# A change to a kernel

A Trainium2 kernel in raw Bass. Each change is traced through the code before it is run; then its result is given, and at the end why.

## The inputs

From the reference program:

~~~python
D_MODEL = 1024
BATCH = 1
SEQ = 256
DEPTH = 2
DEC_BATCH = 8
DEC_SEQ = 8
PAST_LEN = 1024
PAGE_SIZE = 128
HEAD_DIM = 64
ATTN_W = D_MODEL // 2
N_Q_HEADS = ATTN_W // HEAD_DIM
N_KV_HEADS = N_Q_HEADS // 4
Q_GROUP = N_Q_HEADS // N_KV_HEADS
KV_W = N_KV_HEADS * HEAD_DIM
WINDOW = 128
BLOCK = 128
ROT_DIM = HEAD_DIM // 4
ROPE_THETA = 500000.0
SSM_W = D_MODEL - ATTN_W
SSM_GROUP_CH = 16
N_SSM_GROUPS = SSM_W // SSM_GROUP_CH
SSM_STATE = 64
DT_MIN = 1e-3
DT_MAX = 1e-1
MIX_W = ATTN_W + SSM_W
IN_W = ATTN_W + 2 * KV_W + ATTN_W + 2 * SSM_W
SPLIT_IDX = (ATTN_W, ATTN_W + KV_W, ATTN_W + 2 * KV_W, 2 * ATTN_W + 2 * KV_W,
             2 * ATTN_W + 2 * KV_W + SSM_W)
EPS = 1e-6
NEG_INF = -1e30
kernel_name = "hymba_swa_sink_s5_adaln_step"
~~~

The reference program's inputs, by name, type and shape:

~~~text
x_prompt: float32 [1, 256, 1024]
x_sample: float32 [8, 8, 1024]
cache_k: float32 [2, 8, 128, 2, 64]
cache_v: float32 [2, 8, 128, 2, 64]
state_ssm_re: float32 [2, 8, 32, 64]
state_ssm_im: float32 [2, 8, 32, 64]
c_prompt: float32 [1, 1024]
c_sample: float32 [8, 1024]
norm_g: float32 [2, 1024]
w_ada: float32 [2, 1024, 3072]
b_ada: float32 [2, 3072]
w_in: float32 [2, 1024, 2304]
attn_sinks: float32 [2, 8]
ssm_a_re: float32 [2, 32, 64]
ssm_a_im: float32 [2, 32, 64]
ssm_log_dt: float32 [2, 32]
ssm_b_re: float32 [2, 32, 64, 16]
ssm_b_im: float32 [2, 32, 64, 16]
ssm_c_re: float32 [2, 32, 16, 64]
ssm_c_im: float32 [2, 32, 16, 64]
ssm_d: float32 [2, 32, 16]
w_glu: float32 [2, 512, 512]
b_glu: float32 [2, 512]
w_out: float32 [2, 1024, 1024]
final_g: float32 [1024]
~~~

## The kernel

This version passes the check below. Parts that the changes do not touch are left out, as marked.

~~~python
from contextlib import ExitStack
import numpy as np
import concourse.bass as bass
from concourse import mybir
from concourse.alu_op_type import AluOpType as ALU
F32 = mybir.dt.float32
F32R = mybir.dt.float32r
ACT = mybir.ActivationFunctionType
AX = mybir.AxisListType
P = 128
D = 1024
KT = D // P
DEPTH = 2
SEQ = 256
NB = 8
T = 8
NS = NB * T
TOK = SEQ + NS
J = TOK // T
JP = SEQ // T
PAD = 16
NPAIR = 2 * J + PAD
HD = 64
NQ = 4
KV = 2
WIN = 128
COL_K, COL_V, COL_ZA, COL_U, COL_ZS = 512, 640, 768, 1280, 1792
NI = 16
GC = 16
NST = 64
G = 2 * NI
MT = 4
# ... lines 33 to 35 left out
CT = 1 + NB
SCALE = HD ** -0.5
ROT = HD // 4
GELU_A = 0.044715
GELU_B = 0.7978845608028654
TWO_PI = 6.283185307179586
PI_1, PI_2 = 6.28125, 0.0019350051879882812
# ... lines 43 to 50 stand in the diff
                                          4 * DEPTH * KT + 2 * DEPTH * MT, 4 * DEPTH * KT + 2 * DEPTH * MT + KT)
AC = 512
ADA_SS, ADA_GATE = (0, 2, 1, 3), (4, 5)
AROW = 32
DENSE = ([f"u{m}" for m in range(4)] + [f"q{m}" for m in range(4)] + ["k", "v"]
         + [f"za{m}" for m in range(4)] + [f"zs{m}" for m in range(4)]
# ... lines 57 to 84 left out
TURNED_AFTER = ({"u3": (0, 1, 2, 3), "q0": (4, 5), "q1": (6,), "q2": (7,)},
                {"out7": (0, 1, 2, 3), "rms": (4, 5), "u1": (6, 7)})
# ... lines 87 to 89 left out
def work_jobs():
    jobs = [(0, "cT")] + [(0, f"xT{k}") for k in range(4)] + [(0, "rowsT")] + [(0, f"xT{k}") for k in range(4, KT)]
    for l in range(DEPTH):
        ahead = l + 1 < DEPTH
# ... lines 94 to 109 stand in the diff
                                  "sc10", "sc11", "sc12", "sc13", "ss0", "ss1", "at4", "state")]
        if ahead:
            jobs.append((l + 1, "at2"))
        jobs += [(l, x) for x in ("PT0", "PT1", "PT2", "PT3", "at5", "PT4", "PT5", "PTc", "PTn", "pv0", "pv1", "pvs")]
        if ahead:
            jobs.append((l + 1, "at3"))
    return jobs + [(DEPTH, job) for job in LAST_JOBS]
def constants():
    c = np.zeros((P, C_END), np.float32)
    c[:, C_ID:C_ID + P] = np.eye(P, dtype=np.float32)
    half = ROT // 2
# ... lines 121 to 134 stand in the diff
    b4, t = r // 32, r % T
    for half_b in range(2):
        m = np.full((P, WIN + NS), NEG, np.float32)
        m[:, :WIN][np.arange(WIN)[None, :] >= t[:, None]] = 0.0
        col = np.arange(NS)
        m[:, WIN:][(col[None, :] // T == (half_b * 4 + b4)[:, None]) & (col[None, :] % T <= t[:, None])] = 0.0
        c[:, C_MS + half_b * (WIN + NS):C_MS + (half_b + 1) * (WIN + NS)] = m
    for i in range(NQ):
        c[i, C_SEL:C_SEL + P] = (r // T % NQ == i)
    return c
class Ring:
# ... lines 146 to 152 left out
    def bank(self, l, job):
        return self.banks[self._at(l, job)[0]]
    def room(self, l, job):
        b, k = self._at(l, job)
        return self._emptied[b], k
    def ready(self, l, job):
        b, k = self._at(l, job)
        return self._filled[b], k + 1
    def taken(self, l, job):
        b, k = self._at(l, job)
        return self._emptied[b], k + 1
    def filled(self, l, job):
        return self._filled[self._at(l, job)[0]]
    def emptied(self, l, job):
        return self._emptied[self._at(l, job)[0]]
class Steps:
    def __init__(self, eng, sem):
        self.eng, self.sem, self.n = eng, sem, 0
    def add(self, ins):
        self.n += 1
        ins.then_inc(self.sem, 1)
    def wait(self):
        self.eng.wait_ge(self.sem, self.n)
    def restart(self):
        if self.n:
            self.wait()
# ... lines 179 to 200 left out
def build(nc, a, out):
    ctx = ExitStack()
    with ctx:
        def sb(name, shape, dt=F32):
            return ctx.enter_context(nc.sbuf_tensor(name, shape, dt))
        def sem(name):
            return ctx.enter_context(nc.semaphore(name))
# ... lines 208 to 215 stand in the diff
        w_lo = sb("w_lo", [P, HL, D], F32R)
# ... lines 217 to 224 stand in the diff
        rstd = sb("rstd", [P, 3, 4])
        u_sb = sb("u_sb", [P, MT, T, J])
# ... lines 227 to 241 left out
        WB = R2[:, :].rearrange("p (n r i q) -> p n r i q", n=4, r=2, i=4)
        PT = R2[:, 0:3072].rearrange("p (n v q) -> p n v q", n=3, v=KV)
# ... lines 244 to 246 left out
        kc = R3[:, 0:1024].rearrange("p (b d) -> p b d", b=NB)
        h0 = R3[:, 1024:1024 + 2 * P].rearrange("p (r q) -> p r q", r=2)
# ... lines 249 to 255 left out
        coef = sb("coef", [P, DEPTH, 2, NI])
        Bsb = sb("Bsb", [P, DEPTH, 2, NI, GC])
# ... lines 258 to 272 stand in the diff
        for n in range(1, 4):
# ... lines 274 to 280 stand in the diff
            return (ga if k < MT else gs)[:, k % MT, :]
        small = sb("small", [P, DEPTH, S_END])
# ... lines 283 to 287 left out
        warm = sb("warm", [P, 1])
        sm = sb("sm", [P, 3, 5, 8])
# ... lines 290 to 296 stand in the diff
        Bbar = sb("Bbar", [P, 2, NI, GC])
        Asd = sb("Asd", [P, 2, NI, T + 1])
        Cdif = sb("Cdif", [P, NI, GC])
        crow = R3[0:CT, 0:D]
        cexp = R3[0:CT, D:2 * D]
# ... lines 302 to 304 left out
        sel = R1[0:NQ, 330:330 + P]
        sinkc = R1[0:NQ, 320:324]
# ... lines 307 to 338 left out
        rest_in, bbar_ready, sinks_turned = sem("rest_in"), sem("bbar_ready"), sem("sinks_turned")
# ... lines 340 to 344 left out
        proj = Ring(banks[0:2], [sem(f"proj_filled{b}") for b in range(2)],
                    [sem(f"proj_emptied{b}") for b in range(2)], proj_jobs())
        ada = Ring(banks[2:3], [sem("ada_filled")], [sem("ada_emptied")], ADA_JOBS)
        work = Ring(banks[3:8], [sem(f"work_filled{b}") for b in range(5)],
                    [sem(f"work_emptied{b}") for b in range(5)], work_jobs())
# ... lines 350 to 352 left out
            return y_dram[16 * h:16 * h + 16, :, t, :].rearrange("g c j -> c g j")
        def scaled_at(l, k):
# ... lines 355 to 360 stand in the diff
        hblk_zero = sem("hblk_zero")
# ... lines 362 to 372 left out
        mod_ready = sem("mod_ready")
# ... lines 374 to 379 stand in the diff
        y1_ready, y_sq, y_arg, y_tanh = sem("y1_ready"), sem("y_sq"), sem("y_arg"), sem("y_tanh")
# ... lines 381 to 385 left out
        def _(sp):
            def ada_rows(l, kind, m):
                c0, r0 = (ADA_SS if kind == "ss" else ADA_GATE)[m // 4] * AC, m % 4 * 2 * P
                return a["w_ada"][l, r0:r0 + 2 * P, c0:c0 + AC].rearrange("(k p) c -> p k c", p=P)
            def load(l, unit):
# ... lines 391 to 398 left out
                elif kind in ("q", "za"):
                    for kv in reversed(range(KV)):
                        c0 = (0 if kind == "q" else COL_ZA) + kv * NQ * HD + m * HD
                        src = a["w_in"][l, :, c0:c0 + HD].rearrange("(k p) c -> p k c", p=P)
                        sp.dma_start(tiles[:, :, kv * HD:(kv + 1) * HD], src).then_inc(landed, 16)
# ... lines 404 to 407 left out
                elif kind == "glu":
                    src = a["w_glu"][l, :, m * 2 * P:(m + 1) * 2 * P].rearrange("(k p) c -> p k c", p=P)
                    sp.dma_start(dst.rearrange("p (k c) -> p k c", k=MT), src).then_inc(landed, 16)
                else:
                    for kv in range(KV):
                        r0 = kv * NQ * HD
                        src = a["w_out"][l, r0:r0 + NQ * HD, m * P:(m + 1) * P].rearrange("(k p) c -> p k c", p=HD)
                        sp.dma_start(tiles[kv * HD:(kv + 1) * HD, 0:MT, :], src).then_inc(landed, 16)
                    src = a["w_out"][l, MT * P:, m * P:(m + 1) * P].rearrange("(k p) c -> p k c", p=P)
                    sp.dma_start(tiles[:, MT:KT, :], src).then_inc(landed, 16)
            def caches(l):
# ... lines 419 to 422 left out
                for r, name in enumerate(("state_ssm_re", "state_ssm_im")):
                    src = a[name][own].rearrange("o b (i h) p -> (o b i) (h p)", h=2)
                    sp.dma_start(h0[:, r, :], src).then_inc(h0_in, 16)
# ... lines 426 to 429 left out
            def skew(l, s):
                if s == SKEW_AT[l].count(None):
                    sp.wait_ge(zeros_set, 5)
                    sp.wait_ge(*work.taken(l, "K0"))
# ... lines 434 to 537 left out
        def _(pe):
            def mm(out_, lhsT, rhs, start, stop, free=False):
                return nc.tensor.matmul(out_, lhsT, rhs, start=start, stop=stop, skip_group_check=free)
# ... lines 541 to 562 left out
            def turn_inputs_B():
                pe.wait_ge(b_in, 16 * 2)
                for n in range(2):
                    b = proj.bank(0, f"BT{n}")
                    for c in range(8):
                        src = Braw[:, n * 8 + c:2048:GC]
# ... lines 569 to 579 left out
            def turn_sinks():
                b = ada.bank(0, "sinks")
                pe.wait_ge(sinks_in, 48)
                pe.wait_ge(*ada.room(0, "sinks"))
                mm(b[:, 0:DEPTH * KV], sel, sinkc, True, True).then_inc(sinks_turned, 1)
            def first_squares():
                pe.wait_ge(*work.room(0, "rms"))
# ... lines 587 to 591 left out
                    o, toks = work.bank(0, "rms")[rows, tile:tile + 1], slice(t0, t0 + rows.stop - rows.start)
# ... lines 593 to 595 left out
                ins.then_inc(work.filled(0, "rms"), 1)
            def sum_squares(l, job, layers):
                pe.wait_ge(*work.room(l, job))
# ... lines 599 to 606 left out
                ins.then_inc(work.filled(l, job), 1)
            def spread_root(l):
                pe.wait_ge(rstd_done, l + 1)
                pe.wait_ge(*work.room(l, "rb"))
                for tile, rows in enumerate((P, P, NS)):
                    ins = mm(work.bank(l, "rb")[:, tile * P:tile * P + rows],
                             rstd[0:rows, 0, tile:tile + 1].to_broadcast([rows, P]), ident[0:rows, 0:rows], True, True)
                ins.then_inc(work.filled(l, "rb"), 1)
            def modulation(l, unit):
                kind, m = unit.rstrip("0123456789"), int(unit.lstrip("abcdefghijklmnopqrstuvwxyz"))
                x, n = (0 if kind == "ss" else 4) + m // 4, m % 4
                if n == 0:
                    pe.wait_ge(*ada.room(l, f"am{x}"))
                b = ada.bank(l, f"am{x}")
                src = place(l, unit)
# ... lines 622 to 627 left out
            def turn_modulation(l, x):
                pe.wait_ge(*ada.taken(l, f"am{x}"))
                pe.wait_ge(*work.room(l, f"at{x}"))
# ... lines 631 to 633 left out
                ins.then_inc(work.filled(l, f"at{x}"), 1)
            def modulations(l, unit):
                for after, own, x in QUADS[l]:
                    if after == unit:
                        for mod_unit in chunk_units(x):
                            modulation(own, mod_unit)
# ... lines 640 to 645 left out
            def project(l, job):
                o = proj.bank(l, job)[:, 0:TOK]
                pe.wait_ge(hi_done, l * len(DENSE) + DENSE.index(job) + 1)
                pe.wait_ge(*proj.room(l, job))
                for k in range(KT):
                    ins = hi_passes(o, job, k, slice(k * P, (k + 1) * P), k, k == 0)
                ins.then_inc(hi_used, 1)
                pe.wait_ge(used_of(l, job), uses_at(l, job))
                for k in range(KT):
                    ins = lo_pass(o, job, k, slice(k * P, (k + 1) * P), k, k == KT - 1)
                ins.then_inc(proj.filled(l, job), 1)
            def project_two(l, jobs, tiles, together):
                for job, k in [(job, k) for k in tiles for job in jobs] if together else \
                        [(job, k) for job in jobs for k in tiles]:
                    if k == 0:
                        pe.wait_ge(used_of(l, job), uses_at(l, job))
                        pe.wait_ge(*proj.room(l, job))
                    if together or job == jobs[0]:
# ... lines 664 to 666 left out
                    if k == KT - 1:
                        ins.then_inc(hi_used, 1)
# ... lines 669 to 681 stand in the diff
                pe.wait_ge(wb_ready, l * 8 + n + 1)
                b = work.bank(l, job)
                for i in range(4):
                    ins = nc.tensor.transpose(b[:, i * P:(i + 1) * P], WB[:, q, r, i, :], ident)
                ins.then_inc(work.filled(l, job), 1)
            def values(l):
                pe.wait_ge(*proj.taken(l, "v"))
# ... lines 689 to 695 stand in the diff
                    pe.wait_ge(*work.taken(0, "cT"))
                    for m in range(2):
# ... lines 698 to 721 left out
                else:
                    for n in TURNED_AFTER[l]["out7"]:
                        turn_B(l, n)
                    sum_squares(l, "rms", l + 1)
                    for n in TURNED_AFTER[l]["rms"]:
# ... lines 727 to 731 left out
                for m in range(2, 4):
                    project(l, f"u{m}")
                for n in TURNED_AFTER[l].get("u3", ()):
                    turn_B(l, n)
# ... lines 736 to 743 stand in the diff
                        pe.wait_ge(h0_in, l * 32 + 32)
                        pe.wait_ge(*work.room(l, "h0"))
                        for r in range(2):
                            ins = nc.tensor.transpose(work.bank(l, "h0")[:, r * P:(r + 1) * P], h0[:, r, :], ident)
                        ins.then_inc(work.filled(l, "h0"), 1)
# ... lines 749 to 751 left out
                for n in range(8):
                    job, r, q = f"S{n}", n % 2, n // 2
                    pe.wait_ge(*work.room(l, job))
# ... lines 755 to 759 left out
                    ins.then_inc(work.filled(l, job), 1)
                pe.wait_ge(cache_in, l * 16 + 16)
                for n in range(2):
                    pe.wait_ge(*work.room(l, f"kcT{n}"))
                    for q in range(4):
                        ins = nc.tensor.transpose(work.bank(l, f"kcT{n}")[:, q * P:(q + 1) * P], kc[:, n * 4 + q, :], ident)
                    ins.then_inc(work.filled(l, f"kcT{n}"), 1)
                def kernels():
                    pe.wait_ge(g_ready, l + 1)
                    pe.wait_ge(blocks_set, 2)
                    pe.wait_ge(*work.room(l, "K0"))
                    for n in range(4):
                        for r in range(2):
                            for q in range(4):
                                i = 4 * q + n
                                ins = mm(work.bank(l, "K0")[q * 2 * GC:(q + 1) * 2 * GC, n * P:(n + 1) * P],
# ... lines 776 to 787 stand in the diff
                project(l, "za0")
                modulations(l, "za0")
# ... lines 790 to 803 stand in the diff
                    pe.wait_ge(*work.room(l, job))
                    for i in range(NQ):
                        ins = mm(work.bank(l, job)[:, i * P:(i + 1) * P], qT[rows, i, 0:P], kT[rows, 0:P], True, True)
                    ins.then_inc(work.filled(l, job), 1)
                def carried(n):
                    pe.wait_ge(*work.room(l, f"y{n}"))
                    for q in range(4):
                        i = 4 * n + q
                        for r in range(2):
                            at = 1280 + (r * NI + i) * 2 * J
                            mm(work.bank(l, f"y{n}")[:, q * NPAIR:(q + 1) * NPAIR],
                               Gm[:, r, i, 1:T + 1].rearrange("p t c -> p (t c)"), R1[:, at:at + NPAIR],
                               r == 0 and q == 0, False, True)
                def local(n):
# ... lines 818 to 825 left out
                    ins.then_inc(work.filled(l, f"y{n}"), 1)
# ... lines 827 to 836 left out
                for kv in range(KV):
                    rows = slice(kv * HD, (kv + 1) * HD)
                    for n in range(2):
                        job = f"sc1{2 * kv + n}"
                        pe.wait_ge(*work.room(l, job))
# ... lines 842 to 844 left out
                        ins.then_inc(work.filled(l, job), 1)
                for kv in range(KV):
                    rows = slice(kv * HD, (kv + 1) * HD)
                    job = f"ss{kv}"
                    pe.wait_ge(*work.room(l, job))
                    pe.wait_ge(*work.taken(l, "kcT0"))
                    pe.wait_ge(*work.taken(l, "kcT1"))
# ... lines 852 to 859 left out
                    ins.then_inc(work.filled(l, job), 1)
                turn_modulation(l, 4)
                pe.wait_ge(*work.room(l, "state"))
# ... lines 863 to 869 left out
                ins.then_inc(work.filled(l, "state"), 1)
                pe.wait_ge(*work.taken(l, "vT"))
# ... lines 872 to 876 left out
                def turn_probabilities(tiles):
                    for n in tiles:
                        pe.wait_ge(p_ready, l * 3 + (1 if n < 2 else 2))
                        job, kv = f"PT{n}", n % 2
                        pe.wait_ge(*work.room(l, job))
                        for i in range(NQ):
                            src = P0[:, kv, i, :] if n < 2 else P1[:, kv, i, (n // 2 - 1) * P:(n // 2) * P]
                            ins = nc.tensor.transpose(work.bank(l, job)[:, i * P:(i + 1) * P], src, ident)
                        ins.then_inc(work.filled(l, job), 1)
                turn_probabilities(range(4))
                for m in range(4):
# ... lines 888 to 890 left out
                    pe.wait_ge(*proj.room(l, f"glu{m}"))
# ... lines 892 to 986 left out
        def _(act):
# ... lines 988 to 998 left out
            def inputs_B():
                for n in range(2):
                    act.wait_ge(*proj.ready(0, f"BT{n}"))
                    src = proj.bank(0, f"BT{n}")[:, :].rearrange("p (c w) -> p w c", c=8)
# ... lines 1003 to 1009 left out
            def inputs_C():
                for n in range(4):
                    l, r = n // 2, n % 2
                    act.wait_ge(*work.ready(0, f"CT{n}"))
                    for h in range(2):
                        rows = slice(h * NST, (h + 1) * NST)
                        src = work.bank(0, f"CT{n}")[rows, :].rearrange("p (i h c) -> p i h c", h=2, c=GC)[:, :, h, :]
                        ins = fn(Csb[rows, l, r], src, ACT.Copy, scale=(-1.0 if r else 1.0))
                        if h == 1:
                            ins.then_inc(work.emptied(0, f"CT{n}"), 1)
                        else:
                            step.add(ins)
                step.wait()
# ... lines 1023 to 1031 left out
            def hi_part(l, n):
                unit = DENSE[n]
                act.wait_ge(loaded_of(l, unit), loads_at(l, unit))
                if n >= HL or l:
                    act.wait_ge(hi_used, l * len(DENSE) + n - HL + 1)
                fn(w_hi[:, n % HL, :], place(l, unit), ACT.Copy).then_inc(hi_done, 1)
# ... lines 1038 to 1041 left out
            def modulation_rows(l, x):
                unit = f"ss{4 * x + 3}" if x < 4 else f"gate{4 * x - 13}"
                act.wait_ge(used_of(l, unit), uses_at(l, unit))
                n = AM_JOBS.index((l, f"am{x}"))
                if n:
                    before, job = AM_JOBS[n - 1]
                    act.wait_ge(*work.ready(before, f"at{job[2:]}"))
                fn(arow_of(l, x), ada.bank(l, f"am{x}")[:, :], ACT.Copy).then_inc(ada.emptied(l, f"am{x}"), 1)
# ... lines 1050 to 1052 left out
            for l in range(DEPTH):
                step.restart()
                def turned_B(n):
                    act.wait_ge(*work.ready(l, f"WB{n}"))
                    src = work.bank(l, f"WB{n}")[:, :].rearrange("p (i q) -> p i q", i=4)
                    fn(WB[:, n // 2, n % 2], src, ACT.Copy)\
                        .then_inc(work.emptied(l, f"WB{n}"), 1)
# ... lines 1060 to 1071 left out
                for k in range(KT):
                    if l == 0 and k in (2, 4):
                        modulation_rows(0, 2 if k == 2 else 3)
                    if k % 4 == 0:
                        act.wait_ge(ts_done, l * 2 + k // 4 + 1)
                        fn(h_hi[:, k:k + 4, SEQ:TOK], (ga, gs)[k // 4][:, :, SEQ:TOK], ACT.Copy).then_inc(hhs_done, 1)
                    act.wait_ge(mod_ready, (2 if k < 4 else 4) if l == 0 else l * 6 + 4)
                    act.wait_ge(*scaled_at(l, k))
                    fn(h_hi[:, k, 0:SEQ], xn(k)[:, 0:SEQ], ACT.Identity, bias=mod[:, k, 0:1]).then_inc(hhi_done, 1)
                for m in range(4):
                    act.wait_ge(*proj.ready(l, f"u{m}"))
                    fn(u_sb[:, m], proj.bank(l, f"u{m}")[:, 0:TOK].rearrange("p (j t) -> p t j", t=T), ACT.Copy)\
                        .then_inc(proj.emptied(l, f"u{m}"), 1)
# ... lines 1085 to 1088 left out
                    if (l, m) == (0, 1):
# ... lines 1090 to 1092 left out
                        for h in range(2):
                            rows = slice(h * NST, (h + 1) * NST)
                            fn(Bblk[rows, :, :, h, :], Bbar[rows], ACT.Copy).then_inc(blocks_set, 1)
                    for n in TURNED_AFTER[l].get(f"u{m}", ()):
# ... lines 1097 to 1105 stand in the diff
                    raw_rows(m, f"q{m}")
                    hi_part(l, 6 + m)
# ... lines 1108 to 1114 left out
                for n in range(8):
                    job, r, q = f"S{n}", n % 2, n // 2
                    act.wait_ge(*work.ready(l, job))
                    for h in range(2):
                        rows = slice(h * NST, (h + 1) * NST)
                        src = work.bank(l, job)[rows, 0:4 * NPAIR].rearrange(
                            "p (i x) -> p i x", i=4)[:, :, h * J:(h + 1) * J]
                        ins = fn(Ssb[rows, r, 4 * q:4 * q + 4, :], src, ACT.Copy)
                        if h == 1:
                            ins.then_inc(work.emptied(l, job), 1)
                        else:
                            step.add(ins)
                for n in range(2):
                    act.wait_ge(*work.ready(l, f"kcT{n}"))
                    fn(kcT[:, 4 * n:4 * n + 4, :], work.bank(l, f"kcT{n}")[:, :].rearrange("p (b w) -> p b w", b=4),
                       ACT.Copy).then_inc(work.emptied(l, f"kcT{n}"), 1)
                def kernel_rows():
                        act.wait_ge(*work.ready(l, "K0"))
                        for q in range(4):
                            ins = fn(Ksb[0:2 * GC, 4 * q:4 * q + 4, :],
                                     work.bank(l, "K0")[q * 2 * GC:(q + 1) * 2 * GC, :].rearrange("p (n x) -> p n x", n=4),
                                     ACT.Copy)
                            if q == 3:
                                ins.then_inc(work.emptied(l, "K0"), 1)
                            else:
                                step.add(ins)
# ... lines 1141 to 1146 stand in the diff
                hi_part(l, 11)
                act.wait_ge(*work.ready(l, "vT"))
                step.add(fn(vtok[:, 0:2, :], work.bank(l, "vT")[:, 0:2 * P].rearrange("p (n q) -> p n q", n=2), ACT.Copy))
                fn(vtok[0:NS, 2, :], work.bank(l, "vT")[0:NS, 2 * P:3 * P], ACT.Copy).then_inc(work.emptied(l, "vT"), 1)
                def gate(n, job):
                    act.wait_ge(*proj.ready(l, job))
                    if n >= 2:
                        before = f"za{n - 2}" if n - 2 < 4 else f"zs{n - 6}"
                        act.wait_ge(*proj.taken(l, before))
                    fn(ez[:, n % 2, :], proj.bank(l, job)[:, 0:TOK], ACT.Tanh, scale=0.5).then_inc(gate_tanh, 1)
# ... lines 1157 to 1159 left out
                for m in range(2):
                    gate(m, f"za{m}")
                    if m == 0 and l + 1 < DEPTH:
                        modulation_rows(l + 1, 1)
                    hi_part(l, 12 + m)
                    if m == 0:
                        act.wait_ge(zeros_set, 5)
                        act.wait_ge(*work.taken(l, "K0"))
                        for s in range(SKEW_AT[l].count(None)):
# ... lines 1169 to 1174 stand in the diff
                step.wait()
                act.wait_ge(*work.taken(l, "ktok"))
                for prompt, sample, src, new in ((out[2], out[6], ktok, 1), (out[3], out[7], vtok, 2)):
                    act.dma_start(prompt[own].rearrange("o b w v d -> (o b w) (v d)"), src[:, new - 1, :])\
# ... lines 1179 to 1189 stand in the diff
                    for v in heads:
                        for i in range(n):
# ... lines 1192 to 1194 left out
                    if KV - 1 in heads:
                        fn(sm[:, g, 3, 0:KV * n], sm[:, g, 3, 0:KV * n], ACT.Exp).then_inc(p_exp, 1)
                act.wait_ge(fin_ready, l + 1)
                for h in range(2):
                    for n in (2 * h, 2 * h + 1):
                        act.wait_ge(*work.ready(l, f"y{n}"))
                        src = work.bank(l, f"y{n}")[:, 0:4 * NPAIR].rearrange("p (q x) -> p q x", q=4)[:, :, 0:2 * J]
                        fn(Ysb[:, 8 * n:8 * n + 8, :].rearrange("p (q h) j -> p q (h j)", h=2), src, ACT.Copy)\
                            .then_inc(work.emptied(l, f"y{n}"), 1)
# ... lines 1204 to 1216 left out
                def gelu_hi(m):
                    act.wait_ge(yg_ready, l * MT + m + 1)
                    fn(h_hi[:, MT + m, :], yg[:, m, :], ACT.Copy, scale=0.5).then_inc(yghi, 1)
                def turned_probabilities(n):
                    act.wait_ge(*work.ready(l, f"PT{n}"))
                    fn(PT[:, n // 2, n % 2, :], work.bank(l, f"PT{n}")[:, :], ACT.Copy)\
                        .then_inc(work.emptied(l, f"PT{n}"), 1)
# ... lines 1224 to 1227 left out
                fn(stage[0:NI, 2:4, :], work.bank(l, "state")[0:NI, 2 * P:4 * P].rearrange("p (r q) -> p r q", r=2),
                   ACT.Copy).then_inc(work.emptied(l, "state"), 1)
# ... lines 1230 to 1257 left out
                for pair in ((0, 1), (2, 3)):
                    for m in pair:
# ... lines 1260 to 1264 left out
                        fn(ez[:, m % 2, :], proj.bank(l, f"glu{m}")[:, 0:TOK], ACT.Tanh, scale=0.5,
                           bias=hbglu[:, l, m:m + 1]).then_inc(proj.emptied(l, f"glu{m}"), 1)
# ... lines 1267 to 1271 left out
                fn(PTc, work.bank(l, "PTc")[:, :].rearrange("p (v b q) -> p v b q", v=KV, b=2), ACT.Copy)\
                    .then_inc(work.emptied(l, "PTc"), 1)
                act.wait_ge(*work.ready(l, "PTn"))
                fn(PTn[0:NS], work.bank(l, "PTn")[0:NS, :].rearrange("p (v b q) -> p v b q", v=KV, b=2), ACT.Copy)\
                    .then_inc(work.emptied(l, "PTn"), 1)
# ... lines 1277 to 1319 left out
        def _(dve):
# ... lines 1321 to 1324 left out
            def own(ins):
                step.add(ins)
                step.wait()
# ... lines 1328 to 1413 left out
            def samples(ap):
                return ap[..., SEQ:TOK].rearrange("p (b t) -> p b t", b=NB)
# ... lines 1416 to 1422 left out
            def modulation_of(l, x):
# ... lines 1424 to 1426 left out
                src = work.bank(l, f"at{x}")[:, :].rearrange("p (q j c) -> p q c j", j=4, c=AROW)[:, :, 0:CT, :]
# ... lines 1428 to 1547 left out
            step.wait()
            own(ts(hbglu[:, :, :], small[:, :, S_BGLU:S_BGLU + MT], 0.5, None, ALU.mult))
            for l in range(DEPTH):
                step.restart()
                cur = small[:, l, :]
                rb = work.bank(l, "rb")
# ... lines 1554 to 1558 left out
                def sample_shift(half):
                    rows = sample_rows(half).rearrange("p k (b t) -> p k b t", b=NB)
                    tt(rows, rows, four_tiles(4 * half), ALU.add).then_inc(ts_done, 1)
                def scaled(k):
                    ins = stt(xn(k)[:, 0:SEQ], xT[:, k, 0:SEQ], mod[:, KT + k, 0:1], rb[:, 0:SEQ], ALU.mult, ALU.mult)
                    ins.then_inc(tp_done if k < KT - 1 else work.emptied(l, "rb"), 1)
                def sample_lo(half):
                    dve.wait_ge(hhs_done, l * 2 + half + 1)
# ... lines 1567 to 1576 left out
                dve.wait_ge(*work.ready(l, "rb"))
                if l == 0:
# ... lines 1579 to 1585 left out
                    step.wait()
# ... lines 1587 to 1619 left out
                if l == 0:
# ... lines 1621 to 1627 left out
                    cp(small[:, :, S_SINKS:S_SINKS + KV],
                       ada.bank(0, "sinks")[:, 0:DEPTH * KV].rearrange("p (l s) -> p l s", l=DEPTH))\
                        .then_inc(ada.emptied(0, "sinks"), 1)
                    outputs_summed()
                    carriers(0, 0)
                    dve.wait_ge(rest_in, 16)
                else:
                    for m in range(4):
# ... lines 1636 to 1655 stand in the diff
                        lo_part(l, 7 + m)
                    else:
# ... lines 1658 to 1664 stand in the diff
                if l + 1 < DEPTH:
# ... lines 1666 to 1672 stand in the diff
                else:
                    carriers(l, 3)
                step.add(v.memset(Hst[:, :, :, 0:1], 0.0))
                dve.wait_ge(*work.taken(l, "h0"))
                dve.wait_ge(*work.taken(l, "S7"))
                step.wait()
# ... lines 1679 to 1683 left out
                half = [P, 2, NI, JP // 2]
# ... lines 1685 to 1690 left out
                def silu(n, job, dst):
                    dve.wait_ge(gate_tanh, l * 8 + n + 1)
                    stt(dst, ez[:, n % 2, :], 1.0, proj.bank(l, job)[:, 0:TOK], ALU.add, ALU.mult).then_inc(proj.emptied(l, job), 1)
# ... lines 1694 to 1702 left out
                own(tt(four, four, wide[:, :, :, 1::2], ALU.add))
# ... lines 1704 to 1710 stand in the diff
                    last = k == JP // 4 - 1
                    step.add(tt(rec[:, 0], H, a32, ALU.mult))
                    step.add(tt(rec[:, 1], Hst[:, ::-1, :, 4 * k], a32i, ALU.mult))
                    step.wait()
                    own(tt(rec[:, 0], rec[:, 0], four[:, :, :, k], ALU.add))
# ... lines 1716 to 1722 stand in the diff
                        lo_part(l, 12 + n)
                        if n == 1 and l + 1 < DEPTH:
# ... lines 1725 to 1747 left out
                def masked(job, g, v, first, heads, masks):
# ... lines 1749 to 1751 left out
                    for i in range(heads):
# ... lines 1753 to 1757 left out
                        if i == heads - 1:
                            ins.then_inc(work.emptied(l, job), 1)
                        else:
                            step.add(ins)
                def maximum(g):
# ... lines 1763 to 1765 left out
                    step.wait()
# ... lines 1767 to 1890 left out
            for n in (1, 3, 5):
                half, tile, rows = n // 3, n % 3, P if n % 3 < 2 else NS
# ... lines 1893 to 1900 left out
            def own(ins):
                step.add(ins)
                step.wait()
# ... lines 1904 to 1994 left out
~~~

## The check

Each version is built for the chip and then run in the instruction-level simulator with its race detector on. The run must end, and the outputs must be finite and agree with the reference within bounds. A version can fail by a data race, a semaphore race, a deadlock, NaN or inf, wrong values, a read of memory that it has not written, or a refusal by the build. The simulator fills memory that was never written with NaN and refuses most reads of bytes that still belong to an earlier tile.

## Change 1, to the kernel above

~~~diff
--- before.py
+++ after.py
@@ -43,8 +43,9 @@
 PI_3 = TWO_PI - PI_1 - PI_2
 PI_SAFE = 3.1415925
 ROUND = 12582912.0
-C_ID, C_ROT, C_COS, C_SIN = 0, 128, 256, 576
-C_MP, C_MS, C_SEL, C_END = 896, 1152, 1536, 1664
+ROW = 400
+C_ID, C_COS, C_SIN = 0, 128, 128 + ROW
+C_MP, C_MS, C_SEL, C_END = 928, 1184, 1568, 1696
 S_G, S_BADA, S_BGLU, S_D, S_SINKP, S_SINKS = 0, 8, 32, 36, 40, 48
 S_A8R, S_A8I, S_A16R, S_A16I, S_A32R, S_A32I, S_END = 50, 66, 98, 114, 146, 162, 194
 R_G, R_BADA, R_BGLU, R_D, R_FIN, R_END = (0, DEPTH * KT, 4 * DEPTH * KT, 4 * DEPTH * KT + DEPTH * MT,
@@ -94,16 +95,13 @@
         if l == 0:
             jobs += [(l, "rms"), (l, "rb")]
             jobs += [(0, f"at{x}") for x in range(4)] + [(0, f"CT{n}") for n in range(4)]
-            jobs += [(l, x) for x in ("WB0", "WB1", "WB2", "WB3", "WB4", "WB5", "rope0", "WB6", "rope1", "WB7", "h0",
-                                      "rope2")]
+            jobs += [(l, x) for x in ("WB0", "WB1", "WB2", "WB3", "WB4", "WB5", "WB6", "WB7", "h0")]
         else:
-            jobs += [(l, x) for x in ("WB0", "WB1", "WB2", "WB3", "rms", "WB4", "WB5", "rb", "WB6", "WB7", "rope0",
-                                      "rope1", "h0", "rope2")]
+            jobs += [(l, x) for x in ("WB0", "WB1", "WB2", "WB3", "rms", "WB4", "WB5", "rb", "WB6", "WB7", "h0")]
         if ahead:
             jobs.append((l + 1, "at0"))
         jobs += [(l, f"S{n}") for n in range(8)]
-        jobs += [(l, x) for x in (("kcT0", "kcT1", "rope3", "rope4", "vT", "K0") if l == 0 else
-                                  ("kcT0", "kcT1", "rope3", "K0", "rope4", "vT"))]
+        jobs += [(l, x) for x in (("kcT0", "kcT1", "vT", "K0") if l == 0 else ("kcT0", "kcT1", "K0", "vT"))]
         if ahead:
             jobs.append((l + 1, "at1"))
         jobs += [(l, x) for x in ("ktok", "sc00", "sc01", *[f"y{n}" for n in range(4)],
@@ -121,14 +119,13 @@
     inv = (np.float32(500000.0) ** (-np.arange(half, dtype=np.float32) / np.float32(half))).astype(np.float32)
     pos = np.concatenate([np.arange(SEQ), np.tile(PAST + np.arange(T), NB)]).astype(np.float32)
     ang = pos[None, :] * inv[:, None]
-    c[:, C_COS:C_COS + TOK] = 1.0
-    for kv in range(KV):
-        a = kv * HD
-        for d in range(half):
-            c[a + d, C_COS:C_COS + TOK] = c[a + d + half, C_COS:C_COS + TOK] = np.cos(ang[d])
-            c[a + d, C_SIN:C_SIN + TOK] = -np.sin(ang[d])
-            c[a + d + half, C_SIN:C_SIN + TOK] = np.sin(ang[d])
-            c[a + d + half, C_ROT + a + d] = c[a + d, C_ROT + a + d + half] = 1.0
+    for p in range(P):
+        h, d, piece = p // 32 % 2, p // 4 % half, p % 4
+        tok = np.concatenate([np.tile(np.arange(SEQ), NQ),
+                              (SEQ + T * np.arange(NB)[:, None, None] + np.arange(T) + 0 * np.arange(NQ)[:, None]).ravel(),
+                              np.arange(TOK)])[piece * ROW:(piece + 1) * ROW]
+        c[p, C_COS:C_COS + ROW] = np.cos(ang[d, tok])
+        c[p, C_SIN:C_SIN + ROW] = np.sin(ang[d, tok]) * (1.0 if h else -1.0)
     r = np.arange(P)
     diff = P + r[:, None] - np.arange(2 * P)[None, :]
     c[:, C_MP:C_MP + 2 * P] = np.where((diff >= 0) & (diff <= WIN), 0.0, NEG)
@@ -208,8 +205,7 @@
         banks = [ctx.enter_context(nc.psum_tensor(f"bank{b}", [P, 512], F32)) for b in range(8)]
         const = sb("const", [P, C_SEL])
         ident = const[:, C_ID:C_ID + P]
-        rot = const[:, C_ROT:C_ROT + P]
-        cos, sin = const[:, C_COS:C_COS + TOK], const[:, C_SIN:C_SIN + TOK]
+        cos, sin = const[:, C_COS:C_COS + ROW], const[:, C_SIN:C_SIN + ROW]
         mean = sb("mean", [P, P])
         raw = sb("raw", [P, RAW, D])
         w_hi = sb("w_hi", [P, HL, D], F32R)
@@ -217,8 +213,8 @@
         xT = sb("xT", [P, KT, TOK])
         h_hi = sb("h_hi", [P, KT, TOK], F32R)
         h_lo = sb("h_lo", [P, KT, TOK], F32R)
-        hn = sb("hn", [P, 2, TOK])
-        hf = sb("hf", [P, 2, TOK])
+        hh = sb("hh", [P, 4 * TOK])
+        hn = hh[:, 0:2 * TOK].rearrange("p (n t) -> p n t", n=2)
         ez = sb("ez", [P, 2, TOK])
         sq = ez
         sqsum = sb("sqsum", [P, TOK])
@@ -258,15 +254,17 @@
         Csb = sb("Csb", [P, DEPTH, 2, NI, GC])
         Bblk = sb("Bblk", [P, 2, NI, 2, GC])
         pt = sb("pt", [P, 2, 4 * GC * T])
-        qT = sb("qT", [P, NQ, SEQ])
-        qs = sb("qs", [P, NB, NQ, T])
-        kT = sb("kT", [P, TOK])
-        qraw, rt = hn, hf
+        qk = sb("qk", [P, (NQ + 1) * TOK])
+        qT = qk[:, 0:NQ * SEQ].rearrange("p (i n) -> p i n", i=NQ)
+        qs = qk[:, NQ * SEQ:NQ * TOK].rearrange("p (b i t) -> p b i t", b=NB, i=NQ)
+        kT = qk[:, NQ * TOK:]
+        vraw = hn[:, 0, :]
+        pairs = hh[:, TOK:TOK + 2 * ROW].rearrange("p (n x) -> p n x", n=2)
         vtok = sb("vtok", [P, 3, P])
         ktok = R3[:, 2048:2048 + 2 * P].rearrange("p (n q) -> p n q", n=2)
         kcT = sb("kcT", [P, NB, WIN])
         vc = U[:, :, :].rearrange("p g j -> p (g j)")[:, 0:NB * P].rearrange("p (b q) -> p b q", b=NB)
-        spare = [qT[:, :, :].rearrange("p i n -> p (i n)"), kcT[:, :, :].rearrange("p b n -> p (b n)"),
+        spare = [qk[:, 0:D], kcT[:, :, :].rearrange("p b n -> p (b n)"),
                  R3[:, 0:D], R3[:, D:2 * D]]
         spare += [Toep[:, 0:8, :].rearrange("p g q -> p (g q)"), R1[:, 2560:2560 + D],
                   pt[:, :, :].rearrange("p n x -> p (n x)"), scan[:, :, :].rearrange("p n x -> p (n x)")]
@@ -274,7 +272,7 @@
             spare.append(Gm[:, :, :, :, :].rearrange("p r i t c -> p (r i t c)")[:, n * D:(n + 1) * D])
         spare += [R2[:, 3 * D:4 * D], Upad[:, 0:D], u_sb[:, :, :, :].rearrange("p m t j -> p (m t j)")[:, 0:D]]
         fin = sb("fin", [P, 2, 1 + NB, NI])
-        stage = hn[:, :, :].rearrange("p a b -> p (a b)")[:, 0:4 * P].rearrange("p (n q) -> p n q", n=4)
+        stage = hh[:, 0:4 * P].rearrange("p (n q) -> p n q", n=4)
         ga = sb("ga", [P, MT, TOK])
         gs = sb("gs", [P, MT, TOK])
         def xn(k):
@@ -290,7 +288,7 @@
         rec = sb("rec", [P, 2, 2, NI])
         def arow_of(l, x):
             return R3[:, 2048:2048 + AC] if l == 0 and x < 4 or l == 1 and x < 2 else \
-                hn[:, :, :].rearrange("p a b -> p (a b)")[:, 0:AC]
+                hh[:, 0:AC]
         wide = scan[:, 0, :].rearrange("p (r i k) -> p r i k", r=2, i=NI)
         prod = scan[:, 1, :].rearrange("p (r i k) -> p r i k", r=2, i=NI)
         ge = scan[:, :, 0:TOK]
@@ -355,6 +353,11 @@
             return (tp_done, l * (KT - 1) + k + 1) if k < KT - 1 else work.taken(l, "rb")
         def h_at(l, k):
             return h_ready, l * (KT + 2) + k + 2 + k // 4
+        def rope_rows(v, d, n):
+            return qk[v * HD + d:v * HD + d + n, :].rearrange("p (c x) -> p c x", x=ROW)
+        def pair_rows(n, v, d, count):
+            p = v * 64 + 4 * d
+            return pairs[p:p + 4 * count, n, :].rearrange("(p c) x -> p c x", c=4)
         def output_ring(n):
             return proj if f"yT{n}" in LAST_PROJ_JOBS else work
         dve_step, act_step, pool_step = sem("dve_step"), sem("act_step"), sem("pool_step")
@@ -374,6 +377,7 @@
         mean_set = sem("mean_set")
         wb_ready, g_ready, zeros_set = sem("wb_ready"), sem("g_ready"), sem("zeros_set")
         H_ready, fin_ready = sem("H_ready"), sem("fin_ready")
+        rope_in, rope_done, rope_back = sem("rope_in"), sem("rope_done"), sem("rope_back")
         gate_tanh = sem("gate_tanh")
         max_ready, p_exp, p_ready = sem("max_ready"), sem("p_exp"), sem("p_ready")
         mixhi, mix_ready = sem("mixhi"), sem("mix_ready")
@@ -669,13 +673,6 @@
                     ins = lo_pass(o, job, k, cols, k, k == KT - 1)
                     if k == KT - 1:
                         ins.then_inc(proj.filled(l, job), 1)
-            def rope(l, n):
-                job = f"rope{n}"
-                if (l, n) == (0, 0):
-                    pe.wait_ge(rest_in, 16)
-                pe.wait_ge(*work.room(l, job))
-                pe.wait_ge(*proj.taken(l, f"q{n}" if n < 4 else "k"))
-                mm(work.bank(l, job)[:, 0:TOK], rot, qraw[:, n % 2, :], True, True).then_inc(work.filled(l, job), 1)
             def turn_B(l, n):
                 job, r, q = f"WB{n}", n % 2, n // 2
                 pe.wait_ge(*work.room(l, job))
@@ -689,7 +686,7 @@
                 pe.wait_ge(*work.room(l, "vT"))
                 b = work.bank(l, "vT")
                 for n, rows in enumerate((P, P, NS)):
-                    ins = nc.tensor.transpose(b[0:rows, n * P:(n + 1) * P], qraw[:, 1, n * P:n * P + rows], ident)
+                    ins = nc.tensor.transpose(b[0:rows, n * P:(n + 1) * P], vraw[:, n * P:n * P + rows], ident)
                 ins.then_inc(work.filled(l, "vT"), 1)
             for l in range(DEPTH):
                 if l == 0:
@@ -736,8 +733,6 @@
                 for m in range(4):
                     project(l, f"q{m}")
                     modulations(l, f"q{m}")
-                    if m:
-                        rope(l, m - 1)
                     for n in TURNED_AFTER[l].get(f"q{m}", ()):
                         turn_B(l, n)
                     if m == 2:
@@ -776,12 +771,10 @@
                                          Bblk[:, r, i].rearrange("p h c -> p (h c)"),
                                          Gm[:, r, i, 0:T].rearrange("p t c -> p (t c)"), r == 0, r == 1, True)
                     ins.then_inc(work.filled(l, "K0"), 1)
-                rope(l, 3)
                 project(l, "k")
                 if l:
                     kernels()
                 project(l, "v")
-                rope(l, 4)
                 values(l)
                 if l == 0:
                     kernels()
@@ -790,14 +783,14 @@
                 project(l, "za1")
                 if l + 1 < DEPTH:
                     turn_modulation(l + 1, 1)
+                for m in range(2, 4):
+                    project(l, f"za{m}")
+                    modulations(l, f"za{m}")
                 pe.wait_ge(*work.room(l, "ktok"))
-                pe.wait_ge(*work.taken(l, "rope4"))
+                pe.wait_ge(rope_back, (l + 1) * 32)
                 b = work.bank(l, "ktok")
                 nc.tensor.transpose(b[:, 0:P], kT[:, P:2 * P], ident)
                 nc.tensor.transpose(b[0:NS, P:2 * P], kT[:, SEQ:TOK], ident).then_inc(work.filled(l, "ktok"), 1)
-                for m in range(2, 4):
-                    project(l, f"za{m}")
-                    modulations(l, f"za{m}")
                 for kv in range(KV):
                     rows = slice(kv * HD, (kv + 1) * HD)
                     job = f"sc0{kv}"
@@ -1097,9 +1090,13 @@
                         turned_B(n)
                 def raw_rows(n, job):
                     act.wait_ge(*proj.ready(l, job))
-                    if n >= 2:
-                        act.wait_ge(*work.taken(l, f"rope{n - 2}"))
-                    fn(qraw[:, n % 2, :], proj.bank(l, job)[:, 0:TOK], ACT.Copy).then_inc(proj.emptied(l, job), 1)
+                    src = proj.bank(l, job)[:, 0:TOK]
+                    if n < 4:
+                        step.add(fn(qT[:, n, :], src[:, 0:SEQ], ACT.Copy))
+                        step.wait()
+                    fn(qs[:, :, n, :] if n < 4 else kT if job == "k" else vraw,
+                       src[:, SEQ:].rearrange("p (b t) -> p b t", b=NB) if n < 4 else src,
+                       ACT.Copy).then_inc(proj.emptied(l, job), 1)
                 for m in range(4):
                     if m == 3 and l + 1 < DEPTH:
                         modulation_rows(l + 1, 0)
@@ -1141,6 +1138,13 @@
                         step.wait()
                 raw_rows(4, "k")
                 hi_part(l, 10)
+                for m in range(4):
+                    act.wait_ge(*proj.taken(l, f"q{m}"))
+                act.wait_ge(*proj.taken(l, "k"))
+                for v in range(KV):
+                    act.dma_start(pair_rows(0, v, 0, 16), rope_rows(v, 0, 16)).then_inc(rope_in, 16)
+                    for h in range(2):
+                        act.dma_start(pair_rows(1, v, 8 * h, 8), rope_rows(v, 8 - 8 * h, 8)).then_inc(rope_in, 16)
                 if l:
                     kernel_rows()
                 raw_rows(5, "v")
@@ -1169,6 +1173,14 @@
                             for h in range(2):
                                 act.dma_start(Toep[s * GC:(s + 1) * GC, h::2, s * GC:P],
                                               Ksb[h * GC:(h + 1) * GC, :, 0:P - s * GC]).then_inc(skew_in, 16)
+                act.wait_ge(rope_done, l + 1)
+                for v in range(KV):
+                    act.dma_start(rope_rows(v, 0, 16), pair_rows(0, v, 0, 16)).then_inc(rope_back, 16)
+                for m in range(2, 4):
+                    gate(m, f"za{m}")
+                    hi_part(l, 12 + m)
+                    if m == 3:
+                        modulation_rows(l, 4)
                 act.wait_ge(*work.ready(l, "ktok"))
                 step.add(fn(ktok[:, 0, :], work.bank(l, "ktok")[:, 0:P], ACT.Copy))
                 fn(ktok[0:NS, 1, :], work.bank(l, "ktok")[0:NS, P:2 * P], ACT.Copy).then_inc(work.emptied(l, "ktok"), 1)
@@ -1179,11 +1191,6 @@
                         .then_inc(kv_stored, 16)
                     act.dma_start(sample[own, :, WIN - T:WIN].rearrange("o b t v d -> (o b) t (v d)"),
                                   src[0:NS, new, :]).then_inc(kv_stored, 16)
-                for m in range(2, 4):
-                    gate(m, f"za{m}")
-                    hi_part(l, 12 + m)
-                    if m == 3:
-                        modulation_rows(l, 4)
                 def exponentials(g, heads=range(KV)):
                     buf, n = ((P0, NQ), (P1, NQ), (Ps, 2))[g]
                     act.wait_ge(max_ready, l * 3 + g + 1)
@@ -1636,20 +1643,11 @@
                         lo_part(l, m + 2)
                         if m % 2:
                             carriers(l, m // 2)
-                def rope(n):
-                    job = f"rope{n}"
-                    if n:
-                        dve.wait_ge(*work.taken(l, f"rope{n - 1}"))
-                    dve.wait_ge(*proj.taken(l, f"q{n}" if n < 4 else "k"))
-                    step.add(tt(rt[:, 0, :], qraw[:, n % 2, :], cos, ALU.mult))
-                    dve.wait_ge(*work.ready(l, job))
-                    own(tt(rt[:, 1, :], work.bank(l, job)[:, 0:TOK], sin, ALU.mult))
-                    if n < 4:
-                        step.add(tt(qT[:, n, :], rt[:, 0, 0:SEQ], rt[:, 1, 0:SEQ], ALU.add))
-                        tt(qs[:, :, n, :], samples(rt[:, 0, :]), samples(rt[:, 1, :]), ALU.add)\
-                            .then_inc(work.emptied(l, job), 1)
-                    else:
-                        tt(kT[:, :], rt[:, 0, :], rt[:, 1, :], ALU.add).then_inc(work.emptied(l, job), 1)
+                def rope():
+                    dve.wait_ge(rope_in, (l + 1) * 96)
+                    step.add(tt(pairs[:, 0, :], pairs[:, 0, :], cos, ALU.mult))
+                    own(tt(pairs[:, 1, :], pairs[:, 1, :], sin, ALU.mult))
+                    tt(pairs[:, 0, :], pairs[:, 0, :], pairs[:, 1, :], ALU.add).then_inc(rope_done, 1)
                 lo_part(l, 6)
                 for m in range(3):
                     if m < 2:
@@ -1658,7 +1656,6 @@
                         dve.wait_ge(*work.ready(l, "h0"))
                         cp(Hst[:, :, :, JP:J], work.bank(l, "h0")[:, 0:2 * P].rearrange(
                             "p (r b i) -> p r i b", r=2, b=NB)).then_inc(work.emptied(l, "h0"), 1)
-                    rope(m)
                     if l and m == 0:
                         carriers(l, 2)
                 lo_part(l, 9)
@@ -1666,7 +1663,6 @@
                     modulation_of(l + 1, 0)
                 if l == 0:
                     carriers(0, 1)
-                    rope(3)
                     carriers(0, 2)
                     carriers(0, 3)
                     lo_part(l, 10)
@@ -1704,7 +1700,6 @@
                 own(tt(four, four, cross, ALU.add))
                 own(cp(Hst[:, :, :, 4], four[:, :, :, 0]))
                 if l:
-                    rope(3)
                     lo_part(l, 10)
                 for k in range(1, JP // 4):
                     H = Hst[:, :, :, 4 * k]
@@ -1716,7 +1711,8 @@
                     own(tt(fin[:, :, 0, :] if last else Hst[:, :, :, 4 * k + 4], rec[:, 0], rec[:, 1], ALU.add))
                     if k == 1:
                         lo_part(l, 11)
-                        rope(4)
+                    if k == 4:
+                        rope()
                     if k in GATES_AT:
                         n = GATES_AT.index(k)
                         silu(n, f"za{n}", ga[:, n, :])
~~~

### Trace

1. Hunks in diff order.
- Constants: `C_ROT` goes, and `ROW = 400` sizes the cos and sin tables.
- `work_jobs`: the five rope jobs per layer leave the five-bank ring.
- `constants()`: a table per partition with fields h, d and piece.
- Buffers: `hn`+`hf` become `hh` [128, 1280], and `qT`, `qs`, `kT` become views of `qk` [128, 1600]. New are `vraw` = hh 0:320 and `pairs` = hh 320:1120. `spare[0]`, `stage` and `arow_of` are re-expressed.
- Helpers `rope_rows` and `pair_rows`; semaphores `rope_in`, `rope_done`, `rope_back`.
- PE: rope matmuls removed, `vraw` transposed, za2/za3 moved ahead of ktok, new wait on `rope_back`.
- ACT: `raw_rows` writes qT/qs/kT/vraw, six gather DMAs and two return DMAs are added, and gates 2 and 3 and `modulation_rows(l, 4)` move ahead of the ktok copy.
- DVE: five rope calls become one at k == 4.

2. Constant columns: C_ID 128 wide, C_COS 128:528, C_SIN 528:928, C_MP 928:1184, C_MS 1184:1568 (2 x 192), C_SEL 1568:1696. `const` is [P, 1568] and holds everything before C_SEL. No overlap.

3. Do the tables match the data order? `qk` has 5 x 320 = 1600 = 4 x 400 columns. Columns 0:1024 are qT, head-major (`np.tile(np.arange(SEQ), NQ)`). Columns 1024:1280 are qs in (b, i, t), and the table's middle array broadcasts to (8, 4, 8) in that order. Columns 1280:1600 are kT. Piece c of row d lands on partition v*64 + 4d + c. Partition 37, for example, has h = 1, d = 1, piece = 1, which is row 9, second piece. The partner `pair_rows(1, v, 8*h, 8)` takes rows 8-8h, the opposite half. The sign is -1 for h = 0 and +1 for h = 1, matching the old `-np.sin` and `np.sin`. Values are right if the DMAs address as intended.

4. Do they? `pairs[p:p + 4 * count, n, :].rearrange("(p c) x -> p c x", c=4)` gives dim 0 a step of four partitions and dim 1 a step of one partition. The Trainium skill's DMA page warns that such an SBUF-side pattern builds and runs, but that the chip takes the partition from dim 0 only and applies later steps inside that row. On silicon this would misplace three quarters of `pairs`. Whether the simulator follows the flat reading is not shown. It remains a second hazard, its effect in the check unknown.

5. Counts. Gather: per v one DMA plus two, over two v, is 6 x 16 = 96, and DVE waits `(l + 1) * 96`. Return: 2 x 16 = 32, and PE waits `(l + 1) * 32`. Both demand the full total, so no partial completion satisfies them. `rope_done` rises once per layer and ACT waits l+1.

6. Are the gather's source bytes complete? `raw_rows` for q0: qT[0], `step.wait()`, then qs with the increment of `proj.emptied`. ACT then waits `proj.taken` for q0..q3 and k before issuing. Completion is awaited, not only issue order. Rows 16:64 never pass through the DMA and keep their raw values, the old cos = 1, sin = 0 rule.

7. Are DVE operands legal? `pairs[:, 0, :]`, `cos` and `sin` are all SBUF, start at partition 0 and have 400 columns. The two multiplies touch different halves of `pairs`. `own` waits on the step count, which includes the first multiply, before the addition. The addition increments `rope_done` on completion.

8. Removed waits. PE's `rest_in` wait left with rope0; DVE still has `dve.wait_ge(rest_in, 16)` in layer 0. Room for the ring follows job indices, and the removed jobs have no remaining callers in the printed lines. `vraw` is read by the vT transposes after `proj.taken(l, "v")`.

9. Deadlock question: ACT waits `rope_done` before gates 2 and 3, and DVE reaches `rope()` at k = 4 of 1..7. DVE needs at most gates 0 and 1 before k = 4, unless `GATES_AT` puts n = 2 earlier. `GATES_AT` is left out, so this cannot be settled; within k = 4 `rope()` stands before the gate test. PE's `rope_back` wait follows za2 and za3, which need silu 0 and 1, and does not feed `rope_done`. No cycle appears in the printed lines.

10. What else lives in `pairs`? pairs[:, 0] is hh 320:720 and pairs[:, 1] is hh 720:1120. `stage` is hh 0:512. `arow_of(l, 4)` fails both `x < 4` and `x < 2`, so it is `hh[:, 0:AC]` = hh 0:512. It shares columns 320:512 with `pairs[:, 0]`.

11. ACT order after the change, layer 0:
- `act.wait_ge(rope_done, 1)`
- two `act.dma_start(rope_rows(v, 0, 16), pair_rows(0, v, 0, 16)).then_inc(rope_back, 16)`, which read hh 320:720 asynchronously
- gate 2, `hi_part(l, 14)`, gate 3, `hi_part(l, 15)`
- `modulation_rows(l, 4)`, which writes hh 0:512.
Does anything make the last wait for the DMAs' reads? ACT has no wait on `rope_back`. The DMA page states that landing is known from the completion semaphore at its full count; issuing on ACT's queue does not finish the read.

12. Could another engine carry the order? The only `rope_back` wait is PE's, before ktok. The inner waits are:
- gate 2: `proj.ready` za2, `proj.taken` za0
- gate 3: `proj.ready` za3, `proj.taken` za1
- `hi_part`: `loaded_of` and `hi_used`
- `modulation_rows(l, 4)`: `used_of(l, "gate3")` and the previous chunk's `at` job.
PE issues za2, za3 and their modulations before `pe.wait_ge(rope_back, ...)`, so their increments prove nothing about the return DMAs. The silus on DVE do not wait on `rope_back` either. The remaining route is chunk 4's modulations standing after ktok; `QUADS` is left out, but the calls `modulations(l, f"za{m}")` for m = 2, 3 just before ACT's use point to the earlier place. If they came later, ACT would be held there before the ktok copy.

13. Before the change `modulation_rows(l, 4)` overwrote hn after the ktok copy, and rope's buffers had only engine readers. Now an in-flight DMA reads the same 192 columns. If the write wins, rotated q pieces are replaced by modulation rows on the first 32 partitions of `ada` output or more; either way the two accesses are unordered. It repeats in layer 1, where arow_of(1, 4) is also hh 0:512.

14. Remaining places. `stage` is filled by ACT from the state job, which PE fills after its `rope_back` wait, so that overlap is ordered. kT and qT readers on PE follow the same wait. The reuse of `spare[0]` depends on left-out lines.

15. Weighing. The hazard met first is the write of `arow_of(l, 4)` over hh 320:512 while the two return DMAs may still read it; no printed wait orders them on any schedule. Next are the partition-stepping DMA pattern, which could show as unwritten data, and the unseen `GATES_AT`. The forecast is that the race detector will stop this version with a data race.

Verdict before the run: it fails with a data race (chance of passing: 14 in 100).

### Result

The version was refused by the build.

~~~text
AssertionError: Cannot rearrange SBTensorHandle or PSumTensorHandle across different partitions
  line 1988, in kernel: build(nc, a, out)
  line 979, in build: @block.scalar
  line 1145, in _: act.dma_start(pair_rows(0, v, 0, 16), rope_rows(v, 0, 16)).then_inc(rope_in, 16)
  line 360, in pair_rows: return pairs[p:p + 4 * count, n, :].rearrange("(p c) x -> p c x", c=4)
~~~

## Trying a fix

Step 4 found the fault: line 360's `rearrange("(p c) x -> p c x", c=4)` splits partitions, refused from line 1145. Contiguous 16-partition blocks per piece, with tables to match, supply the layout without that split. Steps 11 to 13 add the missing `rope_back` wait before `modulation_rows(l, 4)`.

~~~diff
--- before.py
+++ after.py
@@ -121,5 +121,5 @@
     ang = pos[None, :] * inv[:, None]
     for p in range(P):
-        h, d, piece = p // 32 % 2, p // 4 % half, p % 4
+        h, d, piece = p // half % 2, p % half, p // 16 % 4
         tok = np.concatenate([np.tile(np.arange(SEQ), NQ),
                               (SEQ + T * np.arange(NB)[:, None, None] + np.arange(T) + 0 * np.arange(NQ)[:, None]).ravel(),
@@ -354,9 +354,9 @@
         def h_at(l, k):
             return h_ready, l * (KT + 2) + k + 2 + k // 4
-        def rope_rows(v, d, n):
-            return qk[v * HD + d:v * HD + d + n, :].rearrange("p (c x) -> p c x", x=ROW)
-        def pair_rows(n, v, d, count):
-            p = v * 64 + 4 * d
-            return pairs[p:p + 4 * count, n, :].rearrange("(p c) x -> p c x", c=4)
+        def rope_rows(v, d, n, c):
+            return qk[v * HD + d:v * HD + d + n, c * ROW:(c + 1) * ROW]
+        def pair_rows(n, v, d, count, c):
+            p = v * 64 + 16 * c + d
+            return pairs[p:p + count, n, :]
         def output_ring(n):
             return proj if f"yT{n}" in LAST_PROJ_JOBS else work
@@ -788,5 +788,5 @@
                     modulations(l, f"za{m}")
                 pe.wait_ge(*work.room(l, "ktok"))
-                pe.wait_ge(rope_back, (l + 1) * 32)
+                pe.wait_ge(rope_back, (l + 1) * 128)
                 b = work.bank(l, "ktok")
                 nc.tensor.transpose(b[:, 0:P], kT[:, P:2 * P], ident)
@@ -1143,7 +1143,9 @@
                 act.wait_ge(*proj.taken(l, "k"))
                 for v in range(KV):
-                    act.dma_start(pair_rows(0, v, 0, 16), rope_rows(v, 0, 16)).then_inc(rope_in, 16)
-                    for h in range(2):
-                        act.dma_start(pair_rows(1, v, 8 * h, 8), rope_rows(v, 8 - 8 * h, 8)).then_inc(rope_in, 16)
+                    for c in range(4):
+                        act.dma_start(pair_rows(0, v, 0, 16, c), rope_rows(v, 0, 16, c)).then_inc(rope_in, 16)
+                        for h in range(2):
+                            act.dma_start(pair_rows(1, v, 8 * h, 8, c),
+                                          rope_rows(v, 8 - 8 * h, 8, c)).then_inc(rope_in, 16)
                 if l:
                     kernel_rows()
@@ -1176,9 +1178,11 @@
                 act.wait_ge(rope_done, l + 1)
                 for v in range(KV):
-                    act.dma_start(rope_rows(v, 0, 16), pair_rows(0, v, 0, 16)).then_inc(rope_back, 16)
+                    for c in range(4):
+                        act.dma_start(rope_rows(v, 0, 16, c), pair_rows(0, v, 0, 16, c)).then_inc(rope_back, 16)
                 for m in range(2, 4):
                     gate(m, f"za{m}")
                     hi_part(l, 12 + m)
                     if m == 3:
+                        act.wait_ge(rope_back, (l + 1) * 128)
                         modulation_rows(l, 4)
                 act.wait_ge(*work.ready(l, "ktok"))
@@ -1645,5 +1649,5 @@
                             carriers(l, m // 2)
                 def rope():
-                    dve.wait_ge(rope_in, (l + 1) * 96)
+                    dve.wait_ge(rope_in, (l + 1) * 384)
                     step.add(tt(pairs[:, 0, :], pairs[:, 0, :], cos, ALU.mult))
                     own(tt(pairs[:, 1, :], pairs[:, 1, :], sin, ALU.mult))
~~~

Every copy now pairs equal two-dimensional blocks on consecutive partitions, and the tables use the same block order. Gathers number 2 x 4 x 3 = 24, giving 384 per layer; returns number 8, giving 128. ACT's new wait depends only on copies it has already issued. The left-out `GATES_AT`, left-out uses of `hn` and the reuse of `spare[0]` may still hide a deadlock or race, but a pass is somewhat likelier. Chance of passing: 66 in 100.

The patched version passed the check.

The run confirms that the build accepts the block layout and that its tables and counts of 384 and 128 agree with it; nothing was run on a chip. The patch cures the refusal. Step 4 had found its line, but had not forecast that the build would refuse it. It gives up fewer, larger copies: gathers go from 6 to 24 per layer, returns from 2 to 8. ACT's `rope_back` wait gives up an overlap, and since no run tested it alone, its need is not proven.

## Why change 1 failed

The rule comes from the message: a rearrange of an SBUF or PSUM handle may not cross partitions. Splitting dim 0 of `pairs` leaves a later dim that steps one partition. Python evaluates this argument before `act.dma_start`, so not even the first gather DMA is recorded. Before the change the partner rows came through a matmul with `rot`, so no partition had to be split.

The Trainium skill's DMA page says that an SBUF-side pattern stepping partitions in a later dim builds and runs but mis-addresses; here the builder's rearrange stopped it earlier.

On a chip. The build refuses this version, so no program exists and nothing reaches a chip.

The trace in hindsight. Step 4 reached the deciding line, quoted the rearrange and worked out the partition step. It then took the page's "builds and runs" as the builder's behaviour and asked only how the simulator would address the data. It did not ask whether the Python rearrange accepts a split of dim 0 on an SBUF handle. In the printed code, the other rearranges of SBUF and PSUM tensors keep `p` alone and whole; `"(k p) c -> p k c"` appears on DRAM sources. Step 15 then ranked a run-time race above a build-time question.

The race of steps 10 to 13 was not run. The overlap is real arithmetic: `pairs[:, 0]` at 320:720 against `arow_of` at 0:512. The patched version keeps the overlap and has ACT wait for `rope_back` before the write, so its pass neither confirms nor refutes the race without that wait. Step 15's "on any schedule" overstated step 12, which left `QUADS` open. Step 13's "first 32 partitions" had no printed support: the return DMAs read 64 partitions for each v, 128 in all. Its "rotated q pieces" was too narrow: in the fourth piece hh 320:512 holds columns 1200:1392 of `qk`, and from 1280 on those are `kT`.

To carry over. When a change adds a rearrange to an on-chip tensor, check whether it splits the partition dim, as `"(p c) x -> p c x"` does here, and settle whether the builder accepts it before weighing what the DMA would do with it.
